# Reordering of the retention stage's prologue and first trips on the Pool, Activation and Vector queues

A Trainium2 kernel in raw Bass, reviewed for correctness before it was run.

## The reference

~~~python
import jax, jax.numpy as jnp
from jax import lax
import numpy as np
D_MODEL = 1024
BATCH = 1
SEQ = 1024
DEPTH = 2
DEC_BATCH = 8
DEC_SEQ = 8
PAST_LEN = 1024
PAGE_SIZE = 128
N_SB_LAYERS = (DEPTH + 1) // 2
N_RET_LAYERS = DEPTH // 2
H_A = 8
HD_A = 64
W_A = H_A * HD_A
SB_BIAS_INIT = -6.0
H_B = 4
DK_B = 128
DV_B = 128
F_B = H_B * DK_B
W_B = H_B * DV_B
H_C = 4
DK_C = 256
DV_C = 512
QK_C = H_C * DK_C
W_C = H_C * DV_C
W_EVEN_IN = 4 * W_A + 2 * F_B + 2 * W_B
W_EVEN_MIX = W_A + W_B
W_ODD_IN = 2 * QK_C + 2 * W_C
SPLITS_EVEN = (W_A, 2 * W_A, 3 * W_A, 4 * W_A, 4 * W_A + F_B, 4 * W_A + 2 * F_B, 4 * W_A + 2 * F_B + W_B)
SPLITS_ODD = (QK_C, 2 * QK_C, 2 * QK_C + W_C)
Q_BLOCK = 128
HGRN_CHUNK = 64
RET_CHUNK = 128
ROPE_BASE = 10000.0
NORM_EPS = 1e-6
kernel_name = 'stickbreak_hgrn2_retention_decoder_step'
def rms_norm(x, g=None):
    xf = x.astype(jnp.float32)
    y = xf * lax.rsqrt(jnp.mean(xf * xf, axis=-1, keepdims=True) + NORM_EPS)
    if g is not None:
        y = y * g.astype(jnp.float32)
    return y.astype(x.dtype)
def rotary(x, pos):
    half = x.shape[-1] // 2
    inv = 1.0 / (ROPE_BASE ** jnp.linspace(0.0, 1.0, half, dtype=jnp.float32))
    ang = pos[:, None] * inv[None, :]
    cos = jnp.cos(ang)[None, :, None, :]
    sin = jnp.sin(ang)[None, :, None, :]
    xf = x.astype(jnp.float32)
    x1, x2 = xf[..., :half], xf[..., half:]
    return jnp.concatenate([x1 * cos - x2 * sin, x2 * cos + x1 * sin], axis=-1)
def to_chunks(a, chunk):
    b, t, h, d = a.shape
    return a.reshape(b, t // chunk, chunk, h, d).transpose(1, 0, 3, 2, 4)
def from_chunks(a):
    n, b, h, c, d = a.shape
    return a.transpose(1, 0, 3, 2, 4).reshape(b, n * c, h, d)
def sb_attend(q, k, v, qpos, kpos, bias):
    scale = q.shape[-1] ** -0.5
    z = jnp.einsum('bqhd,bkhd->bhqk', q.astype(jnp.float32), k.astype(jnp.float32)) * scale
    z = z + bias.astype(jnp.float32)[None, :, None, None]
    mask = (kpos[None, :] < qpos[:, None])[None, None]
    log_keep = jnp.where(mask, jax.nn.log_sigmoid(-z), 0.0)
    log_between = lax.cumsum(log_keep, axis=3, reverse=True) - log_keep
    w = jnp.where(mask, jnp.exp(jax.nn.log_sigmoid(z) + log_between), 0.0)
    return jnp.einsum('bhqk,bkhd->bqhd', w, v.astype(jnp.float32))
def sb_prompt(q, k, v, bias):
    b, t, h, d = q.shape
    nb = t // Q_BLOCK
    q_blocks = q.reshape(b, nb, Q_BLOCK, h, d).transpose(1, 0, 2, 3, 4)
    kpos = jnp.arange(t)
    qpos_blocks = kpos.reshape(nb, Q_BLOCK)
    o = lax.map(lambda a: sb_attend(a[0], k, v, a[1], kpos, bias), (q_blocks, qpos_blocks))
    return o.transpose(1, 0, 2, 3, 4).reshape(b, t, h, d)
def gla_chunk_scan(q, k, v, log_f, s0, chunk):
    mask = jnp.tril(jnp.ones((chunk, chunk), dtype=bool))[None, None, :, :, None]
    def step(S, inp):
        qc, kc, vc, gc = inp
        bcum = jnp.cumsum(gc, axis=2)
        o_inter = jnp.einsum('bhtk,bhkv->bhtv', qc * jnp.exp(bcum), S)
        diff = bcum[:, :, :, None, :] - bcum[:, :, None, :, :]
        decay = jnp.exp(jnp.where(mask, diff, -jnp.inf))
        scores = jnp.einsum('bhtk,bhsk,bhtsk->bhts', qc, kc, decay)
        o_intra = jnp.einsum('bhts,bhsv->bhtv', scores, vc)
        blast = bcum[:, :, -1, :]
        S_new = jnp.exp(blast)[..., None] * S + jnp.einsum('bhsk,bhsv->bhkv', kc * jnp.exp(blast[:, :, None, :] - bcum), vc)
        return S_new, o_inter + o_intra
    S_fin, o = lax.scan(step, s0, (to_chunks(q, chunk), to_chunks(k, chunk), to_chunks(v, chunk), to_chunks(log_f, chunk)))
    return from_chunks(o), S_fin
def retention_chunk_scan(q, k, v, log_gamma, s0, chunk):
    idx = jnp.arange(chunk, dtype=jnp.float32)
    rel = idx[:, None] - idx[None, :]
    causal = rel >= 0
    intra_decay = jnp.exp(jnp.where(causal[None], rel[None] * log_gamma[:, None, None], -jnp.inf))
    q_decay = jnp.exp((idx[None, :] + 1.0) * log_gamma[:, None])[None, :, :, None]
    k_decay = jnp.exp((chunk - 1.0 - idx[None, :]) * log_gamma[:, None])[None, :, :, None]
    chunk_decay = jnp.exp(chunk * log_gamma)[None, :, None, None]
    def step(S, inp):
        qc, kc, vc = inp
        o_inter = jnp.einsum('bhtk,bhkv->bhtv', qc, S) * q_decay
        scores = jnp.einsum('bhtk,bhsk->bhts', qc, kc) * intra_decay[None]
        o_intra = jnp.einsum('bhts,bhsv->bhtv', scores, vc)
        S_new = chunk_decay * S + jnp.einsum('bhsk,bhsv->bhkv', kc * k_decay, vc)
        return S_new, o_inter + o_intra
    S_fin, o = lax.scan(step, s0, (to_chunks(q, chunk), to_chunks(k, chunk), to_chunks(v, chunk)))
    return from_chunks(o), S_fin
def even_mixer(h, w_in, w_out, qg, kg, sbb, lb, og, s0, past_k, past_v, chunk):
    f32 = jnp.float32
    b, t, _ = h.shape
    qa, ka, va, ga, qb, fb, ib, gb = jnp.split(h @ w_in, SPLITS_EVEN, axis=-1)
    qa = rms_norm(qa.reshape(b, t, H_A, HD_A), qg)
    ka = rms_norm(ka.reshape(b, t, H_A, HD_A), kg)
    va = va.reshape(b, t, H_A, HD_A)
    if past_k is None:
        oa = sb_prompt(qa, ka, va, sbb)
    else:
        p = past_k.shape[1]
        keys = jnp.concatenate([past_k, ka.astype(past_k.dtype)], axis=1)
        vals = jnp.concatenate([past_v, va.astype(past_v.dtype)], axis=1)
        oa = sb_attend(qa, keys, vals, p + jnp.arange(t), jnp.arange(p + t), sbb)
    fb32 = fb.astype(f32).reshape(b, t, H_B, DK_B)
    lb = lb.reshape(H_B, DK_B)
    log_f = jnp.log(lb + (1.0 - lb) * jax.nn.sigmoid(fb32))
    k_b = (1.0 - lb) * jax.nn.sigmoid(-fb32)
    q_b = jax.nn.silu(qb.astype(f32)).reshape(b, t, H_B, DK_B)
    v_b = ib.astype(f32).reshape(b, t, H_B, DV_B)
    ob, s_new = gla_chunk_scan(q_b, k_b, v_b, log_f, s0, chunk)
    ob = rms_norm(ob, og)
    mix = jnp.concatenate([oa.reshape(b, t, W_A) * jax.nn.silu(ga.astype(f32)),
                           ob.reshape(b, t, W_B) * jax.nn.silu(gb.astype(f32))], axis=-1)
    return mix.astype(h.dtype) @ w_out, ka, va, s_new
def odd_mixer(h, pos, w_in, w_out, s0, chunk):
    f32 = jnp.float32
    b, t, _ = h.shape
    q, k, v, g = jnp.split(h @ w_in, SPLITS_ODD, axis=-1)
    q = rotary(q.reshape(b, t, H_C, DK_C), pos)
    k = rotary(k.reshape(b, t, H_C, DK_C), pos) * (DK_C ** -0.5)
    v = v.astype(f32).reshape(b, t, H_C, DV_C)
    log_gamma = jnp.log1p(-jnp.exp2(-5.0 - jnp.arange(H_C, dtype=f32)))
    o, s_new = retention_chunk_scan(q, k, v, log_gamma, s0, chunk)
    o = rms_norm(o).reshape(b, t, W_C) * jax.nn.silu(g.astype(f32))
    return o.astype(h.dtype) @ w_out, s_new
def setup_inputs(seed: int = 0) -> dict:
    key = jax.random.key(seed)
    ks = jax.random.split(key, 17)
    f32 = jnp.float32
    n_pages = PAST_LEN // PAGE_SIZE
    n_used = DEC_BATCH * n_pages
    n_pool = (5 * n_used + 3) // 4
    nrm = jax.random.normal
    x_prompt = nrm(ks[0], (BATCH, SEQ, D_MODEL), f32)
    x_sample = nrm(ks[1], (DEC_BATCH, DEC_SEQ, D_MODEL), f32)
    cache_k = nrm(ks[2], (N_SB_LAYERS, n_pool, PAGE_SIZE, H_A, HD_A), f32)
    cache_v = nrm(ks[3], (N_SB_LAYERS, n_pool, PAGE_SIZE, H_A, HD_A), f32)
    page_table = jax.random.permutation(ks[4], n_pool)[:n_used].reshape(DEC_BATCH, n_pages).astype(jnp.int32)
    state_hgrn = 0.5 * nrm(ks[5], (N_SB_LAYERS, DEC_BATCH, H_B, DK_B, DV_B), f32)
    state_ret = 0.5 * nrm(ks[6], (N_RET_LAYERS, DEC_BATCH, H_C, DK_C, DV_C), f32)
    norm_g = 1.0 + 0.1 * nrm(ks[7], (DEPTH, D_MODEL), f32)
    w_in_even = nrm(ks[8], (N_SB_LAYERS, D_MODEL, W_EVEN_IN), f32) * D_MODEL ** -0.5
    w_out_even = nrm(ks[9], (N_SB_LAYERS, W_EVEN_MIX, D_MODEL), f32) * W_EVEN_MIX ** -0.5
    q_norm_g = 1.0 + 0.1 * nrm(ks[10], (N_SB_LAYERS, HD_A), f32)
    k_norm_g = 1.0 + 0.1 * nrm(ks[11], (N_SB_LAYERS, HD_A), f32)
    sb_logit_bias = SB_BIAS_INIT + 0.1 * nrm(ks[16], (N_SB_LAYERS, H_A), f32)
    hgrn_lower_bounds = 0.5 * nrm(ks[12], (N_SB_LAYERS + 1, F_B), f32)
    hgrn_out_norm_g = 1.0 + 0.1 * nrm(ks[13], (N_SB_LAYERS, DV_B), f32)
    w_in_odd = nrm(ks[14], (N_RET_LAYERS, D_MODEL, W_ODD_IN), f32) * D_MODEL ** -0.5
    w_out_odd = nrm(ks[15], (N_RET_LAYERS, W_C, D_MODEL), f32) * W_C ** -0.5
    return {'x_prompt': x_prompt, 'x_sample': x_sample, 'cache_k': cache_k, 'cache_v': cache_v,
            'page_table': page_table, 'state_hgrn': state_hgrn, 'state_ret': state_ret,
            'norm_g': norm_g, 'w_in_even': w_in_even, 'w_out_even': w_out_even,
            'q_norm_g': q_norm_g, 'k_norm_g': k_norm_g, 'sb_logit_bias': sb_logit_bias,
            'hgrn_lower_bounds': hgrn_lower_bounds,
            'hgrn_out_norm_g': hgrn_out_norm_g, 'w_in_odd': w_in_odd, 'w_out_odd': w_out_odd}
def reference(x_prompt, x_sample, cache_k, cache_v, page_table, state_hgrn, state_ret, norm_g,
              w_in_even, w_out_even, q_norm_g, k_norm_g, sb_logit_bias, hgrn_lower_bounds,
              hgrn_out_norm_g, w_in_odd, w_out_odd):
    f32 = jnp.float32
    bp, tp, _ = x_prompt.shape
    bs, ts, _ = x_sample.shape
    past_len = page_table.shape[1] * cache_k.shape[2]
    pos_p = jnp.arange(tp, dtype=f32)
    pos_s = past_len + jnp.arange(ts, dtype=f32)
    lower_bounds = jnp.cumsum(jax.nn.softmax(hgrn_lower_bounds.astype(f32), axis=0), axis=0)
    yp, ys = x_prompt, x_sample
    k_p, v_p, k_s, v_s, hg_p, hg_s, rt_p, rt_s = [], [], [], [], [], [], [], []
    for layer in range(DEPTH):
        e = layer // 2
        hp = rms_norm(yp, norm_g[layer])
        hs = rms_norm(ys, norm_g[layer])
        if layer % 2 == 0:
            wts = (w_in_even[e], w_out_even[e], q_norm_g[e], k_norm_g[e], sb_logit_bias[e],
                   lower_bounds[e], hgrn_out_norm_g[e])
            past_k = jnp.take(cache_k[e], page_table, axis=0).reshape(bs, past_len, H_A, HD_A)
            past_v = jnp.take(cache_v[e], page_table, axis=0).reshape(bs, past_len, H_A, HD_A)
            s0p = jnp.zeros((bp, H_B, DK_B, DV_B), f32)
            op, kn, vn, sn = even_mixer(hp, *wts, s0p, None, None, HGRN_CHUNK)
            os_, kn2, vn2, sn2 = even_mixer(hs, *wts, state_hgrn[e].astype(f32), past_k, past_v, ts)
            k_p.append(kn.astype(cache_k.dtype)); v_p.append(vn.astype(cache_v.dtype))
            k_s.append(kn2.astype(cache_k.dtype)); v_s.append(vn2.astype(cache_v.dtype))
            hg_p.append(sn.astype(state_hgrn.dtype)); hg_s.append(sn2.astype(state_hgrn.dtype))
        else:
            s0p = jnp.zeros((bp, H_C, DK_C, DV_C), f32)
            op, sn = odd_mixer(hp, pos_p, w_in_odd[e], w_out_odd[e], s0p, RET_CHUNK)
            os_, sn2 = odd_mixer(hs, pos_s, w_in_odd[e], w_out_odd[e], state_ret[e].astype(f32), ts)
            rt_p.append(sn.astype(state_ret.dtype)); rt_s.append(sn2.astype(state_ret.dtype))
        yp = yp + op
        ys = ys + os_
    return (yp, ys, jnp.stack(k_p), jnp.stack(v_p), jnp.stack(k_s), jnp.stack(v_s),
            jnp.stack(hg_p), jnp.stack(hg_s), jnp.stack(rt_p), jnp.stack(rt_s))
_drawn_inputs = setup_inputs
def setup_inputs(seed=0):
    import zlib
    import numpy as np
    out = dict(_drawn_inputs(seed))
    spreads = {}
    factors = {'q_norm_g': 64.0, 'sb_logit_bias': 64.0, 'cache_k': 8.0, 'cache_v': 8.0}
    for name, (base, spread) in spreads.items():
        noise = np.random.default_rng([zlib.crc32(name.encode()), seed]).standard_normal(out[name].shape)
        drawn = base * np.exp(spread * noise) if base else spread * noise
        out[name] = __import__('jax').numpy.asarray(drawn.astype(out[name].dtype))
    for name, factor in factors.items():
        out[name] = (out[name] * factor).astype(out[name].dtype)
    return out
~~~

## The kernel before

This version passed the check below.

Parts that the change does not touch are left out, as marked.

~~~python
from contextlib import ExitStack, contextmanager
from dataclasses import dataclass
import numpy as np
import concourse.bass as bass
from concourse import mybir
F32 = mybir.dt.float32
F32R = mybir.dt.float32r
I32 = mybir.dt.int32
ACT = mybir.ActivationFunctionType
ALU = mybir.AluOpType
AX_X = mybir.AxisListType.X
P = 128
D = 1024
KD = D // P
TP = 1024
NS, LS = 8, 8
TS = NS * LS
T = TP + TS
NT = TP // P + 1
HA, DA = 8, 64
WA = HA * DA
HB, DB = 4, 128
WB = HB * DB
HC, DK, DV = 4, 256, 512
WC = HC * DV
PAGE = 128
NPAGE = 8
W_EVEN = 4 * WA + 4 * WB
W_ODD = 2 * HC * DK + 2 * WC
EPS = 1e-6
MASKED = -1e30
CAP = 60.0
WBLK = 256
GROUPS = [(0, 364), (364, 362), (726, 362)]
# ... lines 35 to 52 left out
UNITS = {"norm": NT, "copy": NT, "silu_tm": NT, "silu": 12, "plain": 12, "rotary": 12}
BY_VECTOR = ("norm", "copy", "rotary")
BY_TOKEN = ("norm", "copy", "silu_tm")
NSLOT = 4
NBANK = 6
NSTAGE = 3
NX = 4
# ... lines 60 to 66 left out
class Ahead:
    N, NQ, NV = 4 * T + 2 * T + 2 * D, 3, 3
    def __init__(self, nc, ctx, q_fm, k_fm, v_tm, tables, weight):
        sem = lambda n: nc.alloc_semaphore(f"ahead_{n}")
        self.place = ctx.enter_context(nc.sbuf_tensor("ahead_place", [P, self.N], F32))
        self.k_dec = ctx.enter_context(nc.sbuf_tensor("ahead_k_dec", [P, HC], F32))
        self.raw = ctx.enter_context(nc.sbuf_tensor("ahead_raw", [P, 2, D], F32))
# ... lines 74 to 96 left out
    def load(self, sp):
# ... lines 98 to 100 left out
        for dst, src in ((ident, tables[:, 0:P]), (flat(decay), tables[:, P:5 * P]), (self.k_dec[:], tables[:, 15 * P:])):
            sp.dma_start(dst, src).then_inc(self.table_in, 16)
        for n in range(3):
            for dst, src in ((q, q_fm), (k, k_fm)):
                sp.dma_start(dst[:, n], by_head(src)[0][0, :, n]).then_inc(self.qk_in[n], 16)
            sp.dma_start(v[:, n], v_tm[n * P:n * P + P, 0:DV]).then_inc(self.v_in[n], 16)
            if n == 0:
                for dst, src in zip(self.samples(s1), (q_fm, k_fm)):
                    sp.dma_start(dst, by_head(src)[1].rearrange("h p j t -> p h j t")).then_inc(self.smp_qk, 16)
                sp.dma_start(v_s, v_tm[TP:T].rearrange("t (h n) -> t h n", n=DV)).then_inc(self.smp_v, 16)
        sp.dma_start(flat(q_dec), tables[:, 5 * P:9 * P]).then_inc(self.q_dec_in, 16)
        for r in range(2):
# ... lines 113 to 120 left out
def project_in_now(nc, tag, ahead, x_of, gain_dram, weight, segments, consts, qk_gain_dram=None):
    with nc.cleanup_on_exit(), ExitStack() as ctx:
        sb = lambda n, s, d=F32: ctx.enter_context(nc.sbuf_tensor(f"{tag}_{n}", s, d))
        sem = lambda n: nc.alloc_semaphore(f"{tag}_{n}")
        even = tag == "even"
        out = None if even else OutFirst(*_held.pop("out0"))
        bank = [ctx.enter_context(nc.psum_tensor(f"{tag}_bank{i}", [P, 512], F32)) for i in range(NBANK)]
        turn = [ctx.enter_context(nc.psum_tensor(f"{tag}_turn{i}", [P, 4, P], F32)) for i in range(2)]
# ... lines 129 to 144 left out
        if even:
            stage_fm = sb("stage_fm", [P, 2, T])
            negative = _held["negative"] = nc.dram_tensor("sig_neg_fm", (WB, T), F32).ap()
# ... lines 148 to 155 left out
        else:
# ... lines 157 to 167 left out
            NRAW = KD // 2
# ... lines 169 to 190 left out
        NBLK = 2 * sum(n for _, n, _ in segments)
        NCONST = 16 * (4 if even else 2)
# ... lines 193 to 220 left out
        def _(sp):
# ... lines 222 to 239 left out
            else:
# ... lines 241 to 253 left out
                for t in range(2, NT):
                    load_mix(t)
                    if t in (3, 4):
                        load_raw(0, t - 3)
                sp.dma_start(cos, consts["cos"]).then_inc(table_in, 16)
                sp.dma_start(sin, consts["sin"]).then_inc(table_in, 16)
                for half in range(2):
                    sp.wait_ge(w_split, half + 1)
# ... lines 262 to 278 left out
        def _(pool):
            def split_slot(turn_of_slots, slot):
                for half in range(2):
# ... lines 282 to 287 left out
                    pool.wait_ge(w_hi_done, 2 * NSLOT * turn_of_slots + 2 * slot + half + 1)
                    nc.gpsimd.tensor_tensor(lo, r, hi.bitcast(F32), ALU.subtract).then_inc(w_split, 1)
            def load_residual(t):
                if t >= 2:
# ... lines 292 to 295 left out
            if not even:
                for c in range(1, KD, 2):
# ... lines 298 to 303 left out
                    pool.wait_ge(odd_hi, c // 2 + 1)
                    nc.gpsimd.tensor_tensor(ow_lo[:, c, :], r, hi.bitcast(F32), ALU.subtract).then_inc(odd_split, 1)
                for t in range(2, NT):
                    load_residual(t)
# ... lines 308 to 453 left out
        def _(act):
# ... lines 455 to 544 left out
            def split_hi(t):
# ... lines 546 to 549 left out
                nc.scalar.copy(m_hi[:, t % 2, :, 0:r], mix[:, t % 2, :, 0:r]).then_inc(m_hi_done, 1)
            def round_weights(c):
                act.wait_ge(oraw_in[c % NRAW], 16 * (c // NRAW) + 16)
                nc.scalar.copy(ow_hi[:, c, :], oraw[:, c % NRAW, :]).then_inc(even_hi, 1)
# ... lines 554 to 603 left out
        def _(dve):
# ... lines 605 to 608 left out
            def gain_and_split(t):
                r = rows_of(t)
                for k in range(2):
                    dve.wait_ge(hi_done, 2 * t + k + 1)
                    for c in range(4 * k, 4 * k + 4):
                        ins = dve.scalar_tensor_tensor(h_lo[:, c, t * P:t * P + r], turn[k][:, c % 4, 0:r], gain[:, c:c + 1],
                                                       h_hi[:, c, t * P:t * P + r].bitcast(F32), ALU.mult, ALU.subtract)
                    ins.then_inc(lo_done, 1)
                    if t == NT - 1:
# ... lines 618 to 621 left out
            def dve_unit(kind, at, it, sub, u, norm_segments):
                s, j = divmod(u, 6)
                r = rows_of(u) if kind in BY_TOKEN else P
                src = bank[(at["unit"] + sub * UNITS[kind] + u) % NBANK]
# ... lines 626 to 638 left out
                if kind == "norm":
# ... lines 640 to 650 left out
                    dve.tensor_tensor(heads(stage_tm[0:r, slot, :]), heads(head_n[0:r, two, :]),
                                      qk_gain[0:r, norm_segments, :].unsqueeze(1).to_broadcast([r, HA, DA]), ALU.mult).then_inc(staged, 1)
                elif kind == "copy":
                    dve.wait_ge(full, this)
                    dve.wait_ge(left_tm[slot], slot_left)
                    dve.tensor_copy(stage_tm[0:r, slot, :], src[0:r, :]).then_inc(freed[0], 1)
                elif j % 2 == 1:
                    g0, gn = GROUPS[j // 2]
                    scale = 1.0 if at["fm"] < HC else DK ** -0.5
# ... lines 660 to 669 left out
                    if j == 1:
                        dve.wait_ge(left_fm[s], it * 48 + 48 * (at["fm"] // 2) + 16)
                    dve.tensor_tensor(stage_rot[:, s, 0, g0:g0 + gn], rot[:, 0, 0:gn], rot[:, 2, 0:gn], ALU.subtract).then_inc(staged, 1)
                    dve.tensor_tensor(stage_rot[:, s, 1, g0:g0 + gn], rot[:, 3, 0:gn], rot[:, 1, 0:gn], ALU.add).then_inc(staged, 1)
            def scale(t):
# ... lines 675 to 681 left out
            def split_lo(t):
# ... lines 683 to 685 left out
                dve.wait_ge(m_hi_done, t + 1)
                dve.tensor_tensor(lo, mix[:, t % 2, :, 0:r], hi.bitcast(F32), ALU.subtract).then_inc(m_split, 1)
            def split_weights(c):
                dve.wait_ge(even_hi, c // 2 + 1)
                dve.tensor_tensor(ow_lo[:, c, :], oraw[:, c % NRAW, :], ow_hi[:, c, :].bitcast(F32), ALU.subtract).then_inc(even_split, 1)
            def add(t):
                r = rows_of(t)
# ... lines 693 to 709 left out
            else:
                split_lo(0)
                split_weights(0)
                split_lo(1)
                for c in range(2, KD, 2):
                    split_weights(c)
                dve.wait_ge(const_in, NCONST)
                split_lo(2)
# ... lines 718 to 732 left out
                gain_and_split(NT - 1)
                dve.wait_ge(table_in, 32)
                dve.wait_ge(y_left[0], 16 * (NT // 2 + 1))
            norm_segments = 0
# ... lines 737 to 743 left out
class Pages:
    def __init__(self, nc, ctx, cache_k, cache_v, page_table):
        sb = lambda n, s, d=F32: ctx.enter_context(nc.sbuf_tensor(n, s, d))
# ... lines 747 to 750 left out
        self.table_in = nc.alloc_semaphore("table_in")
        self.k_in = [[nc.alloc_semaphore(f"k_in{i}{g}") for g in range(NPAGE)] for i in range(2)]
        self.v_in = [nc.alloc_semaphore(f"v_in{i}") for i in range(2)]
        self.page_table = page_table
        self.cache_k, self.cache_v = (c.rearrange("g t h d -> g t (h d)") for c in (cache_k, cache_v))
    def load_table(self, sp):
        sp.dma_start(self.table[:], self.page_table.rearrange("(a b) n -> a (b n)", a=1)).then_inc(self.table_in, 16)
        sp.wait_ge(self.table_in, 16)
    def load(self, sp, step, keys):
        i = step % 2
# ... lines 761 to 766 left out
class FirstHead:
    NM = 7
    def __init__(self, nc, ctx, q_fm, sig_fm, neg_fm, bounds, masks):
        sb = lambda n, s, d=F32: ctx.enter_context(nc.sbuf_tensor(f"first_{n}", s, d))
        sem = lambda n: nc.alloc_semaphore(f"first_{n}")
# ... lines 772 to 811 left out
def attend_prompt(nc, q_tm, k_tm, v_tm, gate_fm, bias_dram, mix_fm, consts, pages, first):
    with nc.cleanup_on_exit(), ExitStack() as ctx:
        sb = lambda n, s, d=F32: ctx.enter_context(nc.sbuf_tensor(f"ap_{n}", s, d))
        sem = lambda n: nc.alloc_semaphore(f"ap_{n}")
        NQ = 512
        NZ, NX, ND, NW = 6, 6, 5, 3
        z = [ctx.enter_context(nc.psum_tensor(f"ap_z{i}", [P, NQ], F32)) for i in range(NZ)]
        o = [ctx.enter_context(nc.psum_tensor(f"ap_o{i}", [P, NQ], F32)) for i in range(2)]
# ... lines 820 to 838 left out
        NSTEP = len(steps)
# ... lines 840 to 855 left out
        NPAIR = HA // 2
# ... lines 857 to 881 left out
        def _(pool):
            with pool.Fori(0, NPAIR) as p:
                for i in range(NSTEP):
# ... lines 885 to 890 left out
                    nc.gpsimd.tensor_tensor(k_lo[:, m, lo:NQ], sums[:, i % NX, lo:NQ], k_hi[:, m, lo:NQ].bitcast(F32),
                                            ALU.subtract).then_inc(carry_split, 1)
        @block.tensor
        def _(pe):
# ... lines 895 to 987 left out
        def _(dve):
# ... lines 989 to 994 left out
            with dve.Fori(0, NPAIR) as p:
# ... lines 996 to 1000 left out
                for i in range(4):
                    hi = turned_to(qk_hi, i).bitcast(F32)
                    dve.wait_ge(turn_hi, 4 * p + i + 1)
                    dve.scalar_tensor_tensor(turned_to(qk_lo, i), turn[i], DA ** -0.5 if i < 2 else 1.0, hi,
                                             ALU.mult, ALU.subtract).then_inc(turn_read, 1)
                dve.wait_ge(bias_held, p + 1)
                def cap(i):
# ... lines 1008 to 1045 left out
def attend_samples(nc, q_tm, k_tm, v_tm, gate_fm, bias_dram, mix_fm, consts, pages, first):
    with nc.cleanup_on_exit(), ExitStack() as ctx:
        sb = lambda n, s, d=F32: ctx.enter_context(nc.sbuf_tensor(f"as_{n}", s, d))
        sem = lambda n: nc.alloc_semaphore(f"as_{n}")
        ps = lambda n, s: ctx.enter_context(nc.psum_tensor(f"as_{n}", s, F32))
        HP = HA // 2
        ROWS, NU = HA * LS, 2 * NPAGE
        PAST = NPAGE * PAGE
        ALL = PAST + LS
# ... lines 1055 to 1087 left out
        NFIRST, NCONST = 16 * 5, 16 * 5
        NTURN = NS // 4
# ... lines 1090 to 1210 left out
        TURNED = 2 * NU + 2 * 4
# ... lines 1212 to 1271 left out
        def _(dve):
# ... lines 1273 to 1282 left out
            def sums(it, i):
# ... lines 1284 to 1298 left out
                dve.wait_ge(soft_step, 4 * n + 4)
                dve.scalar_tensor_tensor(k[:], k[:], -1.0, s[:], ALU.mult, ALU.subtract).then_inc(keep_step, 1)
                yield
                dve.wait_ge(keep_step, 4 * n + 3)
# ... lines 1303 to 1323 left out
            for it in range(NTURN):
                if it == NTURN - 1:
                    dve.wait_ge(first.ab_in, 16)
                    for i in range(2):
                        dve.tensor_tensor(first.diff[:, i, :], first.ab[:, 1 - i, :], first.ab[:, i, :], ALU.subtract).then_inc(first.prep, 1)
                parts = iter(())
                for i in range(2):
# ... lines 1331 to 1356 left out
def hgrn_now(nc, first, q_fm, sig_fm, neg_fm, v_tm, gate_fm, out_gain, state_in, state_prompt, state_samples, mix_fm, consts):
    with nc.cleanup_on_exit(), ExitStack() as ctx:
        sb = lambda n, s, d=F32: ctx.enter_context(nc.sbuf_tensor(f"hg_{n}", s, d))
        two = lambda n, s: [sb(f"{n}{i}", s) for i in range(2)]
        four = lambda n, s: [sb(f"{n}{h}", s) for h in range(HB)]
        sem = lambda n: nc.alloc_semaphore(f"hg_{n}")
        ps = lambda n, s: ctx.enter_context(nc.psum_tensor(f"hg_{n}", s, F32))
        NM, NCH, NG = first.NM, TP // P, 2
        NLEV, NPICK, NSAMPLE, APART = NM + 1, 6, 4, 4
# ... lines 1366 to 1397 left out
        NCONST = 16 * 4
# ... lines 1399 to 1623 left out
        def _(pe):
            def level(h, i):
                if i == 0:
                    pe.wait_ge(k_done, h + 1)
                    pe.wait_ge(q_in[h], 16)
                elif i == 1:
                    pe.wait_ge(qd_done, h + 1)
                else:
# ... lines 1632 to 1634 left out
                if i < NPICK:
# ... lines 1636 to 1638 left out
                    for c in range(NCH + 1 if i < NSAMPLE else NCH):
                        for g in range(4 if c < NCH else 2):
                            tok = slice(c * P + 32 * g, c * P + 32 * g + 32)
                            mm = pe.matmul(near[n % 2][32 * g:32 * g + 32, c, :], lhs[:, tok], rhs[:, tok], start=True, stop=True,
                                           skip_group_check=True, tile_position=(0, 32 * g))
                elif i == NPICK:
                    if h:
                        pe.wait_ge(far_read, 3 * h)
# ... lines 1647 to 1733 left out
def retention_out(nc, ahead, q_fm, k_fm, v_tm, g_tm, state_in, state_prompt, state_samples, mix_fm, consts, weight, x_of, y_of):
    with nc.cleanup_on_exit(), ExitStack() as ctx:
        sb = lambda n, s, d=F32: ctx.enter_context(nc.sbuf_tensor(f"rt_{n}", s, d))
        sem = lambda n: nc.alloc_semaphore(f"rt_{n}")
        ps = lambda n, s: ctx.enter_context(nc.psum_tensor(f"rt_{n}", s, F32))
        NCH, J, R = TP // P, DK // P, DV // P
        NGRP, SEQS = 2, NS // 2
        ROWS = SEQS * LS
        NSTEP = HC * NCH
        NQ, NV = ahead.NQ, ahead.NV
# ... lines 1744 to 1752 left out
        k_dec_s = table_s[:, HC * TS + NS:]
        q, k, v, decay, q_dec, ident, scm, v_s, s1_odd, qd, qd_s = ahead.in_retention()
        q_dec_s, k_dec = sb("q_dec_s", [P, HC, TS]), ahead.k_dec
        eps, pick = sb("eps", [P, 1]), sb("pick", [P, ROWS])
# ... lines 1757 to 1774 left out
        y_r, raw_r = y_rest[:].bitcast(F32R), raw[:].bitcast(F32R)
        vs_hi, vs_lo = (raw_r[0:TS, r:r + 2, :].rearrange("t a n -> t (a n)").rearrange("t (h n) -> t h n", h=HC) for r in (0, 2))
        raw_of = lambda h, r: raw[:, r, :] if h else y[3 + r]
        ks_hi, ks_lo = (y_r[0:TS, t - 2, :].rearrange("t (h j n) -> t h j n", h=HC, j=J) for t in (7, 8))
        q_s, k_s = ahead.samples(s1_odd)
        table_in, const_in, smp_qk, smp_v, stacked = ahead.table_in, sem("const_in"), ahead.smp_qk, ahead.smp_v, [sem(f"stacked{s}") for s in range(NS)]
        stacked_k = [sem(f"stacked_k{s}") for s in range(NS)]
        qk_in, v_in, g_in = ahead.qk_in, ahead.v_in, [sem(f"g_in{i}") for i in range(NV)]
        s0_in, gs_in = [sem(f"s0_in{i}") for i in range(SEQS)], [sem(f"gs_in{i}") for i in range(NGRP)]
        raw_in, y_in = ahead.raw_in, [sem(f"y_in{t}") for t in range(NT)]
        first_sc, first_scm, first_kt, first_ks_hi, first_ks, first_vs_hi, first_vs = (
            sem(f"first_{n}") for n in ("sc", "scm", "kt", "ks_hi", "ks", "vs_hi", "vs"))
        table_s_in = sem("table_s_in")
        eps_set, picked, first_qd = sem("eps_set"), sem("picked"), sem("first_qd")
# ... lines 1789 to 1802 left out
        LEFT = 32 * (2 * WC // (2 * WBLK)) * NT // NSTAGE + 16
        NTABLE, NSTACK = 16 * 3, 16 * 3
# ... lines 1805 to 1833 left out
        def _(sp):
            def load_qk(n):
                h, c = divmod(n, NCH)
                for dst, src in ((q, q_cols), (k, k_cols)):
                    sp.dma_start(dst[:, n % NQ], src[h, :, c]).then_inc(qk_in[n % NQ], 16)
            def load_v(n):
                h, c = divmod(n, NCH)
                sp.dma_start(v[:, n % NV], v_rows[c * P:c * P + P, h]).then_inc(v_in[n % NV], 16)
            def load_g(n):
                h, c = divmod(n, NCH)
                sp.dma_start(g[:, n % NV], g_rows[c * P:c * P + P, h]).then_inc(g_in[n % NV], 16)
            def load_s0(n):
                h, c = divmod(n, NCH)
                sp.dma_start(s0[c % SEQS][:], state_in[c, h].rearrange("(j k) v -> k j v", k=P)).then_inc(s0_in[c % SEQS], 16)
            def load_gs(h, grp):
# ... lines 1849 to 1856 left out
            def store_samples(m):
                h, c = divmod(m, NCH)
                sp.wait_ge(s1_done, J * (m + 1))
                sp.dma_start(state_samples[c, h].rearrange("(j k) v -> k j v", k=P), s1[m % 2]).then_inc(s1_left[m % 2], 16)
# ... lines 1861 to 1867 left out
            for n in range(NSTEP):
                h, c = divmod(n, NCH)
                if n + NQ < NSTEP:
                    sp.wait_ge(kt_done, n + 1)
# ... lines 1872 to 1910 left out
                    sp.wait_ge(w_split_d, R // 2 * (h + 1))
                    sp.wait_ge(w_split_p, R // 2 * (h + 1))
                    load_raw(h + 1)
            store_samples(NSTEP - 1)
            for h, t in outs[-NT:]:
                sp.wait_ge(added, 2 * out_of[h, t] + 2)
                sp.dma_start(y_of(t), y[t][0:rows_of(t)]).then_inc(y_left, 16)
            sp.wait_ge(state_left, 16 * HC)
            for i in range(2):
                sp.wait_ge(s1_left[i], 16 * NSTEP // 2)
            sp.wait_ge(y_left, 16 * NT)
        @block.gpsimd
        def _(pool):
            def split_weights(h):
                for r in range(1, R, 2):
                    pool.wait_ge(w_rounded, R * h + r + 1)
                    nc.gpsimd.tensor_tensor(w_lo[:, r, :], raw_of(h, r), w_hi[:, r, :].bitcast(F32), ALU.subtract).then_inc(w_split_p, 1)
            def stack_keys(seq):
                rows, grp = slice(seq * LS, seq * LS + LS), seq // SEQS
                for part, ks in enumerate((ks_hi, ks_hi, ks_lo)):
                    pool.dma_start(k_stack[stack_rows(seq, part), grp].bitcast(F32), ks[rows].bitcast(F32)).then_inc(stacked_k[seq], 16)
            for n in range(NSTEP):
                h, c = divmod(n, NCH)
                if c:
                    pool.wait_ge(qk_in[n % NQ], 32 * (n // NQ) + 32)
                    if n >= 2:
                        pool.wait_ge(o_done, unit_of["step", n - 2] + 1)
                    nc.gpsimd.tensor_tensor(qd[:, n % 2], q[:, n % NQ], q_dec[:, h].unsqueeze(1).to_broadcast([P, J, P]),
                                            ALU.mult).then_inc(qd_done, 1)
                pool.wait_ge(v_rounded, n + 1)
                nc.gpsimd.tensor_tensor(v_lo[:, n % 2], v[:, n % NV], v_hi[:, n % 2].bitcast(F32), ALU.subtract).then_inc(v_split, 1)
                if n == 0:
                    pool.wait_ge(first_ks_hi, HC)
                    pool.wait_ge(first_ks, HC)
                    stack_keys(0)
                    pool.wait_ge(table_in, NTABLE)
                    pool.wait_ge(const_in, 16)
                    pool.wait_ge(ahead.q_dec_in, 16)
                    pool.wait_ge(smp_qk, 32)
                    nc.gpsimd.tensor_tensor(qd_s, q_s, q_dec_s[:].unsqueeze(2).to_broadcast([P, HC, J, TS]), ALU.mult).then_inc(first_qd, 1)
                    for s in range(SEQS):
                        at = s * (ROWS + LS)
                        nc.gpsimd.tensor_copy(pick[:, s * LS:s * LS + LS], ident[:, at:at + LS]).then_inc(picked, 1)
                elif n < NS:
                    stack_keys(n)
                if n == 1:
                    split_weights(0)
                if n >= NCH and (n - 2) % NCH == 1 and n > NCH + 2:
                    split_weights((n - 3) // NCH)
        @block.tensor
        def _(pe):
            kt_s = lambda h: yp[h // 2][0:TS, h % 2 * DK:(h % 2 + 1) * DK].rearrange("t (j n) -> t j n", j=J)
            def product(out, m, v, more=False):
                for j, (a, b) in enumerate(((m[0], v[0]), (m[0], v[1]), (m[1], v[0]))):
                    mm = pe.matmul(out, a, b, start=(j == 0), stop=(j == 2 and not more))
                return mm
            def scores(n):
                pe.wait_ge(qk_in[n % NQ], 32 * (n // NQ) + 32)
                if n:
                    pe.wait_ge(kd_split, n)
                for j in range(J):
                    pe.matmul(sc, k[:, n % NQ, j], q[:, n % NQ, j], start=(j == 0), stop=(j == J - 1))
                for j in range(J):
                    mm = pe.transpose(kt[:, j], k[:, n % NQ, j], ident)
                mm.then_inc(kt_done, 1)
            def turn_out(m):
                pe.wait_ge(gated, m + 1)
# ... lines 1978 to 1986 left out
            def sample_outputs(h, grp):
# ... lines 1988 to 1992 left out
                for s in range(SEQS):
                    pe.matmul(out[s * ROWS:(s + 1) * ROWS, :], scm_s[rows, h, rows], v_s[rows, h], start=True, stop=False,
                              skip_group_check=True, tile_position=(grp * ROWS, s * ROWS))
                for j in range(J):
# ... lines 1997 to 2000 left out
            def sample_states(m):
                h, c = divmod(m, NCH)
                if m < NCH:
                    pe.wait_ge(stacked[m], NSTACK)
# ... lines 2005 to 2012 left out
            def product_out(h, t):
# ... lines 2014 to 2021 left out
                for half in range(2):
# ... lines 2023 to 2035 left out
                    mm.then_inc(full, 1)
            pe.wait_ge(table_in, NTABLE)
            scores(0)
            pe.wait_ge(smp_qk, 32)
# ... lines 2040 to 2049 left out
            for n in range(NSTEP):
                h, c = divmod(n, NCH)
                i, m = n % 2, unit_of["step", n]
                pe.wait_ge(scm_split, n + 1)
# ... lines 2054 to 2095 left out
        def _(act):
# ... lines 2097 to 2102 left out
            load_exp_ln(nc)
            def prepare(n):
                h, c = divmod(n, NCH)
                act.wait_ge(v_in[n % NV], 16 * (n // NV) + 16)
                if n >= 2:
# ... lines 2108 to 2122 left out
            def round_mix(m):
                kind, n = units[m]
                if kind == "step" and n >= 2:
                    act.wait_ge(full, 2 * out_of[(n - 2) // NCH, (n - 2) % NCH] + 2)
                elif kind == "samples" and n >= NGRP:
                    act.wait_ge(full, 2 * out_of[n // NGRP - 1, NT - 1] + 2)
                hi, _, src = parts_of(m)
                act.wait_ge(tr_done, m + 1)
                nc.scalar.copy(hi, src).then_inc(m_rounded, 1)
            def round_weights(h):
                for r in range(R):
                    if h and r < R - 1:
                        act.wait_ge(w_used, (R - 1) * (h - 1) + r + 1)
                    elif h:
                        act.wait_ge(full, 2 * out_of[h - 1, NCH - 1] + 2)
                    act.wait_ge(raw_in[r], 16 * (h + 1))
                    nc.scalar.copy(w_hi[:, r, :], raw_of(h, r)).then_inc(w_rounded, 1)
            def stack(seq):
                rows, grp = slice(seq * LS, seq * LS + LS), seq // SEQS
                for part, vs in enumerate((vs_hi, vs_lo, vs_hi)):
                    act.dma_start(v_stack[stack_rows(seq, part), grp].bitcast(F32), vs[rows].bitcast(F32)).then_inc(stacked[seq], 16)
            act.wait_ge(table_in, NTABLE)
            act.wait_ge(eps_set, 1)
            prepare(0)
            act.wait_ge(smp_v, 16)
            nc.scalar.copy(vs_hi, v_s).then_inc(first_vs_hi, 1)
            act.wait_ge(table_s_in, 16)
            for h in range(HC):
                act.wait_ge(first_kt, HC)
                src = yp[h // 2][0:TS, h % 2 * DK:(h % 2 + 1) * DK].rearrange("t (j n) -> t j n", j=J)
                nc.scalar.activation(ks_hi[:, h], src, ACT.Copy, scale=k_dec_s[:, h:h + 1]).then_inc(first_ks_hi, 1)
            prepare(1)
            act.wait_ge(first_vs_hi, 1)
            act.wait_ge(first_vs, 1)
            stack(0)
            for n in range(NSTEP):
                norm(unit_of["step", n])
                if n + 2 < NSTEP:
                    prepare(n + 2)
                if n + 1 < NS:
                    stack(n + 1)
                if n == 0:
                    round_weights(0)
                for m in turned_in(n):
                    round_mix(m)
                if n % SEQS == 2:
                    norm(unit_of["samples", n // SEQS])
                if n > NCH and n % NCH == 1:
                    round_weights(n // NCH)
            for m in turned_in(NSTEP):
                round_mix(m)
        @block.vector
        def _(dve):
            nc.vector.memset(eps[:], EPS).then_inc(eps_set, 1)
            def prepare(n):
                h, c = divmod(n, NCH)
                dve.wait_ge(kt_done, n + 1)
                if n >= 2:
                    dve.wait_ge(u_done, J * (n - 1))
                dve.tensor_tensor(scm[:, n % 2], sc, decay[:, h], ALU.mult).then_inc(scm_done, 1)
                dve.wait_ge(kd_rounded, n + 1)
                dve.scalar_tensor_tensor(kd_lo[:, n % 2], kt, k_dec[:, h:h + 1], kd_hi[:, n % 2].bitcast(F32),
                                         ALU.mult, ALU.subtract).then_inc(kd_split, 1)
                dve.wait_ge(scm_rounded, n + 1)
                dve.tensor_tensor(scm_lo[:, n % 2], scm[:, n % 2], scm_hi[:, n % 2].bitcast(F32), ALU.subtract).then_inc(scm_split, 1)
            def gate(m):
                kind, n = units[m]
                if kind == "step":
                    dve.wait_ge(g_in[n % NV], 16 * (n // NV) + 16)
                    silu = g[:, n % NV]
                else:
                    dve.wait_ge(gs_in[n % NGRP], 16 * SEQS * (n // NGRP + 1))
                    silu = g_s[:, n % NGRP]
                dve.wait_ge(rs_done, m + 1)
                dve.scalar_tensor_tensor(og[:, m % 2, :], o[m % 2][:], rs[:, m % 2:m % 2 + 1], silu, ALU.mult, ALU.mult).then_inc(gated, 1)
            def split_mix(m):
                hi, lo, src = parts_of(m)
                dve.wait_ge(m_rounded, m + 1)
                dve.tensor_tensor(lo, src, hi.bitcast(F32), ALU.subtract).then_inc(m_split, 1)
            def split_weights(h):
                for r in range(0, R, 2):
                    dve.wait_ge(w_rounded, R * h + r + 1)
                    dve.tensor_tensor(w_lo[:, r, :], raw_of(h, r), w_hi[:, r, :].bitcast(F32), ALU.subtract).then_inc(w_split_d, 1)
            def sample_states(m):
                h, c = divmod(m, NCH)
                dve.wait_ge(s0_in[c % SEQS], 16 * (m // SEQS + 1))
                if m == 1:
                    dve.wait_ge(first_qd, 1)
                if m >= 2:
                    dve.wait_ge(s1_left[m % 2], 16 * (m // 2))
                for j in range(J):
                    dve.wait_ge(us_done, J * m + j + 1)
                    dve.scalar_tensor_tensor(s1[m % 2][:, j], s0[c % SEQS][:, j], gamma[h] ** LS, u[j][:], ALU.mult, ALU.add).then_inc(s1_done, 1)
            def add(h, t):
                rows = rows_of(t)
                if h == 0:
                    dve.wait_ge(y_in[t], 16)
                for half in range(2):
                    cols = slice(half * 512, half * 512 + 512)
                    dve.wait_ge(full, 2 * out_of[h, t] + half + 1)
                    if h:
                        dve.wait_ge(added, 2 * out_of[h - 1, t] + half + 1)
                    if t == NT - 1:
                        dve.tensor_tensor(y[t][0:rows, cols], yp[half][rows:2 * rows, :], y[t][0:rows, cols], ALU.add).then_inc(summed, 1)
                        dve.wait_ge(summed, 2 * h + half + 1)
                    dve.tensor_tensor(y[t][0:rows, cols], yp[half][0:rows, :], y[t][0:rows, cols], ALU.add).then_inc(added, 1)
            dve.wait_ge(table_in, NTABLE)
            prepare(0)
            dve.wait_ge(first_vs_hi, 1)
            dve.tensor_tensor(vs_lo, v_s, vs_hi.bitcast(F32), ALU.subtract).then_inc(first_vs, 1)
            dve.wait_ge(table_s_in, 16)
            dve.wait_ge(first_sc, 1)
            dve.tensor_tensor(scm_s[:], u[0][0:TS, 0:HC * TS].rearrange("t (h s) -> t h s", h=HC), decay_s, ALU.mult).then_inc(first_scm, 1)
            for h in range(HC):
                src = yp[h // 2][0:TS, h % 2 * DK:(h % 2 + 1) * DK].rearrange("t (j n) -> t j n", j=J)
                dve.wait_ge(first_ks_hi, HC)
                dve.scalar_tensor_tensor(ks_lo[:, h], src, k_dec_s[:, h:h + 1], ks_hi[:, h].bitcast(F32),
                                         ALU.mult, ALU.subtract).then_inc(first_ks, 1)
            prepare(1)
            for n in range(NSTEP):
                h, c = divmod(n, NCH)
                if c == 0 and h:
                    dve.wait_ge(state_left, 16 * h)
                for j in range(J):
                    dve.wait_ge(u_done, J * n + j + 1)
                    if c == 0:
                        dve.tensor_copy(state[:, j], u[j][:]).then_inc(state_done, 1)
                    else:
                        dve.wait_ge(state_done, J * (n - 1) + j + 1)
                        dve.scalar_tensor_tensor(state[:, j], state[:, j], gamma[h] ** P, u[j][:], ALU.mult, ALU.add).then_inc(state_done, 1)
                gate(unit_of["step", n])
                if n + 2 < NSTEP:
                    prepare(n + 2)
                step_before, *samples_before = turned_in(n) or [None]
                if n:
                    split_mix(step_before)
                if n == 0:
                    split_weights(0)
                if n:
                    sample_states(n - 1)
                if n % SEQS == 2:
                    gate(unit_of["samples", n // SEQS])
                for x in outs_in(n):
                    add(*x)
                for m in samples_before:
                    split_mix(m)
                if n > NCH and n % NCH == 1:
                    split_weights(n // NCH)
            sample_states(NSTEP - 1)
            for n in range(NSTEP, NSTEP + 2):
                for m in turned_in(n) if n == NSTEP else ():
                    split_mix(m)
                for x in outs_in(n):
                    add(*x)
INPUTS = ["x_prompt", "x_sample", "cache_k", "cache_v", "page_table", "state_hgrn", "state_ret", "norm_g",
          "w_in_even", "w_out_even", "q_norm_g", "k_norm_g", "sb_logit_bias", "hgrn_lower_bounds",
          "hgrn_out_norm_g", "w_in_odd", "w_out_odd"]
OUTPUTS = {
    "y_prompt": (1, TP, D), "y_sample": (NS, LS, D),
    "k_prompt": (1, 1, TP, HA, DA), "v_prompt": (1, 1, TP, HA, DA),
    "k_sample": (1, NS, LS, HA, DA), "v_sample": (1, NS, LS, HA, DA),
    "hgrn_prompt": (1, 1, HB, DB, DB), "hgrn_sample": (1, NS, HB, DB, DB),
    "ret_prompt": (1, 1, HC, DK, DV), "ret_sample": (1, NS, HC, DK, DV),
}
def shape_tables():
    f = np.float32
    out = {"ident": np.eye(P, dtype=f)}
    pos = np.concatenate([np.arange(TP), np.tile(PAGE * NPAGE + np.arange(LS), NS)]).astype(f)
# ... lines 2291 to 2309 left out
    out["reset"] = np.tile(np.where(t < TP, t % P != 0, (t - TP) % LS != 0).astype(f), (P, 1))
# ... lines 2311 to 2324 left out
def build(nc, a, o, consts):
    dram = lambda n, s: nc.dram_tensor(n, s, F32).ap()
# ... lines 2327 to 2329 left out
    tm2 = lambda t: t.rearrange("a b t h d -> (a b t) (h d)")
    k_p, v_p, k_s, v_s = (tm2(o[n]) for n in ("k_prompt", "v_prompt", "k_sample", "v_sample"))
    x_p, x_s = (a[n].rearrange("b t d -> (b t) d") for n in ("x_prompt", "x_sample"))
    def split_tm(prompt, sample):
# ... lines 2334 to 2341 left out
    project_in(nc, "even", x_of, a["norm_g"][0].rearrange("(c p) -> p c", p=P), a["w_in_even"][0], [
        ("norm", 1, whole_tm(q_tm)), ("norm", 1, split_tm(k_p, k_s)), ("copy", 1, split_tm(v_p, v_s)),
        ("silu", 1, rows_fm(ga_fm)), ("silu", 1, rows_fm(qb_fm)), ("plain", 1, rows_fm(fb_fm)),
        ("copy", 1, whole_tm(ib_tm)), ("silu", 1, rows_fm(gb_fm))], consts, (a["q_norm_g"], a["k_norm_g"]))
    mix0 = dram("mix0", (WA + WB, T))
    attend(nc, q_tm, k_p, v_p, k_s, v_s, ga_fm, a["sb_logit_bias"], a["cache_k"][0], a["cache_v"][0], a["page_table"],
           mix0, consts)
    hgrn(nc, qb_fm, fb_fm, ib_tm, gb_fm, a["hgrn_lower_bounds"], a["hgrn_out_norm_g"][0], a["state_hgrn"][0],
# ... lines 2350 to 2365 left out
def make(nc, arrays):
    a = {n: nc.dram_tensor(f"in_{n}", arrays[f"in_{n}"].shape, mybir.dt.from_np(arrays[f"in_{n}"].dtype),
                           kind="ExternalInput").ap() for n in INPUTS}
    consts = {n[6:]: nc.dram_tensor(n, v.shape, mybir.dt.from_np(v.dtype), kind="ExternalInput").ap()
              for n, v in arrays.items() if n.startswith("table_")}
    o = {n: nc.dram_tensor(f"out_{n}", s, F32, kind="ExternalOutput").ap() for n, s in OUTPUTS.items()}
# ... lines 2372 to 2385 left out
~~~

## The change

The change shortens the start of `retention_out` by preparing the first two chunks before the one-off sample work. On Pool, the step preparation becomes a function, and `prepare(1)` runs ahead of the key stacking and the sample query scaling. On Vector, `prepare` is divided into `decay_scores` and `split_step`, so that the second chunk's scores are interleaved with the sample key split. Rounding and splitting the first head's output weights moves to later trips, as the other heads already do.

~~~diff
--- before.py
+++ after.py
@@ -1928,9 +1928,9 @@
             def stack_keys(seq):
                 rows, grp = slice(seq * LS, seq * LS + LS), seq // SEQS
                 for part, ks in enumerate((ks_hi, ks_hi, ks_lo)):
                     pool.dma_start(k_stack[stack_rows(seq, part), grp].bitcast(F32), ks[rows].bitcast(F32)).then_inc(stacked_k[seq], 16)
-            for n in range(NSTEP):
+            def prepare(n):
                 h, c = divmod(n, NCH)
                 if c:
                     pool.wait_ge(qk_in[n % NQ], 32 * (n // NQ) + 32)
                     if n >= 2:
@@ -1938,13 +1938,19 @@
                     nc.gpsimd.tensor_tensor(qd[:, n % 2], q[:, n % NQ], q_dec[:, h].unsqueeze(1).to_broadcast([P, J, P]),
                                             ALU.mult).then_inc(qd_done, 1)
                 pool.wait_ge(v_rounded, n + 1)
                 nc.gpsimd.tensor_tensor(v_lo[:, n % 2], v[:, n % NV], v_hi[:, n % 2].bitcast(F32), ALU.subtract).then_inc(v_split, 1)
+            prepare(0)
+            for n in range(NSTEP):
+                if n == 0:
+                    pool.wait_ge(table_in, NTABLE)
+                    prepare(1)
+                elif n > 1:
+                    prepare(n)
                 if n == 0:
                     pool.wait_ge(first_ks_hi, HC)
                     pool.wait_ge(first_ks, HC)
                     stack_keys(0)
-                    pool.wait_ge(table_in, NTABLE)
                     pool.wait_ge(const_in, 16)
                     pool.wait_ge(ahead.q_dec_in, 16)
                     pool.wait_ge(smp_qk, 32)
                     nc.gpsimd.tensor_tensor(qd_s, q_s, q_dec_s[:].unsqueeze(2).to_broadcast([P, HC, J, TS]), ALU.mult).then_inc(first_qd, 1)
@@ -1952,9 +1958,9 @@
                         at = s * (ROWS + LS)
                         nc.gpsimd.tensor_copy(pick[:, s * LS:s * LS + LS], ident[:, at:at + LS]).then_inc(picked, 1)
                 elif n < NS:
                     stack_keys(n)
-                if n == 1:
+                if n == 3:
                     split_weights(0)
                 if n >= NCH and (n - 2) % NCH == 1 and n > NCH + 2:
                     split_weights((n - 3) // NCH)
         @block.tensor
@@ -2160,12 +2166,12 @@
                 if n + 2 < NSTEP:
                     prepare(n + 2)
                 if n + 1 < NS:
                     stack(n + 1)
-                if n == 0:
-                    round_weights(0)
                 for m in turned_in(n):
                     round_mix(m)
+                if n == 1:
+                    round_weights(0)
                 if n % SEQS == 2:
                     norm(unit_of["samples", n // SEQS])
                 if n > NCH and n % NCH == 1:
                     round_weights(n // NCH)
@@ -2173,14 +2179,16 @@
                 round_mix(m)
         @block.vector
         def _(dve):
             nc.vector.memset(eps[:], EPS).then_inc(eps_set, 1)
-            def prepare(n):
+            def decay_scores(n):
                 h, c = divmod(n, NCH)
                 dve.wait_ge(kt_done, n + 1)
                 if n >= 2:
                     dve.wait_ge(u_done, J * (n - 1))
                 dve.tensor_tensor(scm[:, n % 2], sc, decay[:, h], ALU.mult).then_inc(scm_done, 1)
+            def split_step(n):
+                h, c = divmod(n, NCH)
                 dve.wait_ge(kd_rounded, n + 1)
                 dve.scalar_tensor_tensor(kd_lo[:, n % 2], kt, k_dec[:, h:h + 1], kd_hi[:, n % 2].bitcast(F32),
                                          ALU.mult, ALU.subtract).then_inc(kd_split, 1)
                 dve.wait_ge(scm_rounded, n + 1)
@@ -2226,20 +2234,23 @@
                         dve.tensor_tensor(y[t][0:rows, cols], yp[half][rows:2 * rows, :], y[t][0:rows, cols], ALU.add).then_inc(summed, 1)
                         dve.wait_ge(summed, 2 * h + half + 1)
                     dve.tensor_tensor(y[t][0:rows, cols], yp[half][0:rows, :], y[t][0:rows, cols], ALU.add).then_inc(added, 1)
             dve.wait_ge(table_in, NTABLE)
-            prepare(0)
-            dve.wait_ge(first_vs_hi, 1)
-            dve.tensor_tensor(vs_lo, v_s, vs_hi.bitcast(F32), ALU.subtract).then_inc(first_vs, 1)
+            decay_scores(0)
+            split_step(0)
             dve.wait_ge(table_s_in, 16)
             dve.wait_ge(first_sc, 1)
             dve.tensor_tensor(scm_s[:], u[0][0:TS, 0:HC * TS].rearrange("t (h s) -> t h s", h=HC), decay_s, ALU.mult).then_inc(first_scm, 1)
+            dve.wait_ge(first_vs_hi, 1)
+            dve.tensor_tensor(vs_lo, v_s, vs_hi.bitcast(F32), ALU.subtract).then_inc(first_vs, 1)
+            decay_scores(1)
             for h in range(HC):
+                if h == HC // 2:
+                    split_step(1)
                 src = yp[h // 2][0:TS, h % 2 * DK:(h % 2 + 1) * DK].rearrange("t (j n) -> t j n", j=J)
                 dve.wait_ge(first_ks_hi, HC)
                 dve.scalar_tensor_tensor(ks_lo[:, h], src, k_dec_s[:, h:h + 1], ks_hi[:, h].bitcast(F32),
                                          ALU.mult, ALU.subtract).then_inc(first_ks, 1)
-            prepare(1)
             for n in range(NSTEP):
                 h, c = divmod(n, NCH)
                 if c == 0 and h:
                     dve.wait_ge(state_left, 16 * h)
@@ -2251,16 +2262,17 @@
                         dve.wait_ge(state_done, J * (n - 1) + j + 1)
                         dve.scalar_tensor_tensor(state[:, j], state[:, j], gamma[h] ** P, u[j][:], ALU.mult, ALU.add).then_inc(state_done, 1)
                 gate(unit_of["step", n])
                 if n + 2 < NSTEP:
-                    prepare(n + 2)
+                    decay_scores(n + 2)
+                    split_step(n + 2)
                 step_before, *samples_before = turned_in(n) or [None]
                 if n:
                     split_mix(step_before)
-                if n == 0:
-                    split_weights(0)
                 if n:
                     sample_states(n - 1)
+                if n == 1:
+                    split_weights(0)
                 if n % SEQS == 2:
                     gate(unit_of["samples", n // SEQS])
                 for x in outs_in(n):
                     add(*x)
~~~

## The check

The check is the build for the chip, then a run in the instruction-level simulator with its race detector on. The run must end, and the outputs must be finite and agree with the reference within bounds. The ways it can end:

A. it passes
B. a data race: two accesses to the same memory (SBUF, PSUM or DRAM) that nothing orders, a PSUM bank conflict among them
C. a semaphore race: a wait that different increments can meet, or an increment or clear that is not ordered with a wait and can change what the wait sees
D. deadlock or hang: instructions wait on each other for ever, whether the build finds the cycle, the simulator stops, or the run times out
E. NaN or inf turns up in an output or on the way
F. wrong values: finite, but they differ from the reference by more than the check allows
G. a read of memory that was never written or still holds another tile's data, or an access out of bounds
H. the build refuses the kernel: no space, an operand or instruction that the hardware rules do not allow, or a check of the builder such as low-precision accumulation
I. the chip stops the program with an error

## The review, before the run

**Pool, `prepare(1)` (least trust).** For n = 1, `c` is 1, so it multiplies `q[:, n % NQ]` by `q_dec[:, h]` into `qd[:, 1]`.

- `q_dec` is written by `sp.dma_start(flat(q_dec), tables[:, 5 * P:9 * P]).then_inc(self.q_dec_in, 16)`.
- The old loop waited `pool.wait_ge(ahead.q_dec_in, 16)` in trip 0, and the first `qd` multiply came in trip 1, behind it.
- Now Pool runs `prepare(0)`, `wait_ge(table_in, NTABLE)`, `prepare(1)`, the `first_ks` waits, `stack_keys(0)`, and only then the `q_dec_in` wait.

The hoisted wait does not replace it. `NTABLE` is 48, which is exactly the three DMAs on `table_in`: `ident`, `decay` and `k_dec`. `q_dec` counts on its own semaphore.

The remaining waits before the multiply are these:
- `v_rounded` ≥ 1 leads through Activation's `prepare(0)` to `v_in[0]`, `table_in` and `eps_set`.
- `qk_in[1]` ≥ 32 covers the second chunk's q and k.

All of these loads are issued before the `q_dec` load, which follows the whole three-chunk loop in `Ahead.load`. Even queue order would not make them imply it. The DMA page of the Trainium skill says that only the completion semaphore shows that data has landed. No visible line orders the write before this read. Trip 0 has `c == 0` and reads no `q_dec`, and trips 2 onward come after the wait. The exposed access is this one multiply.

The SBUF is the `ahead_place` tensor, which is shared with an earlier phase. A too-early read could therefore get old finite data. Even if the DMA happens to land in time, a detector that follows semaphores sees an unordered write and read.

**Aliasing in `ahead_place`.** The sizes are q 768, k 768, v 1536, decay 512, q_dec 512, ident 128, scm 256, v_s 2048, s1_odd 1024, qd 512 and qd_s 512. They sum to 8576, which is `6T + 2D`. The earlier writes to `qd[:, 1]` and `scm[:, 1]` therefore need overwrite nothing else.

**Vector order.** `decay_scores(1)` needs `kt_done` ≥ 2, and `scores(1)` needs `kd_split` ≥ 1 from `split_step(0)`. `split_step(1)` needs Activation's `prepare(1)`, which follows `first_ks_hi` and reads `scm_done` ≥ 2. Nothing visible makes these depend on the remaining two `ks_lo` splits, so there is no cycle.

**`yp` reads.** `ks_lo` for h = 2 and 3 now runs after `split_step(1)`. The first output product into `yp` needs `w_split_d` and the mix split, both later on Vector, so those reads are still covered.

**`scm_s` and `vs_lo`.** `scm_s` still precedes `first_scm`. `vs_lo` still waits on `first_vs_hi`, and `stack(0)` waits on `first_vs`.

**Counts.** Pool runs `prepare` exactly once for each n: 0 and 1 up front, none in trip 1, then 2 onward. So `v_split` still gains `NSTEP`, and `qd_done` keeps its count and order. `first_ks` still reaches 4. `kd_split`, `scm_done` and `scm_split` still gain one per step in order.

**Weights of head 0.** Activation rounds at n = 1, Vector splits at n = 1 and Pool splits at n = 3. Later heads use 9, 9 and 11 for head 1, so the offsets match. Pool's `prepare(3)` needs `o_done` of step 1 and `v_rounded` ≥ 4 from Activation trip 1. Neither needs the first output product. Vector adds head 1's outputs only after its trip-9 split, so a two-trip lag is implied and no hang is seen. The hidden SP waits are the residual doubt.

**Shapes and numerics.** No operand, dtype or formula changes. No PSUM matmul flag changes. `sc` and `kt` reuse still goes through `kd_split`.

Chances: A 6%, B 84%, C 1%, D 4%, E 1%, F 2%, G 1%, H 1%, I 0%.

Forecast: B.

## The result

The version failed with a data race.

~~~text
RaceCondition: Single-core race (core 0)
READ(ahead_place) without proper synchronization with prior op WRITE(ahead_place) that updates ahead_q_dec_in to 16, but this READ only waited on ahead_q_dec_in >= 0 since its last clear or decrement (64 increments before that are not counted). The prior op is SDMA packets on HWDGE queue of SP (qSPDynamicHW) engines 0,1,2,3,4,5,6,7,8,9,10,11,12,13,14,15 (#346 on engine 0).
Prior Instruction I-9960 :  SP DMACopy out=[dt.float32@ahead_place_set+3584:[[8576, 128], [1, 512]]] in=[dt.float32@table_ret_p_set+640:[[1924, 128], [1, 512]]] queue=qSPDynamicHW mode=Copy oob_is_err=True cce_op=AluOpType.bypass single_packet=False ant_dge_precooked=True  update:S[ahead_q_dec_in]+=16
Current Instruction I-14865 :  PL TensorTensor wait:S[ahead_qk_in1]>=32 out=[dt.float32@ahead_place_set+6784:[[8576, 128], [1, 256]]] in=[dt.float32@ahead_place_set+256:[[8576, 128], [1, 256]], dt.float32@ahead_place_set+3584:[[8576, 128], [0, 2], [1, 128]]] op=AluOpType.mult  update:S[rt_qd]++1
~~~

## The repair

A later version passed the same check. Against the failing version:

~~~diff
--- before.py
+++ after.py
@@ -1937,27 +1937,27 @@
                         pool.wait_ge(o_done, unit_of["step", n - 2] + 1)
                     nc.gpsimd.tensor_tensor(qd[:, n % 2], q[:, n % NQ], q_dec[:, h].unsqueeze(1).to_broadcast([P, J, P]),
                                             ALU.mult).then_inc(qd_done, 1)
                 pool.wait_ge(v_rounded, n + 1)
                 nc.gpsimd.tensor_tensor(v_lo[:, n % 2], v[:, n % NV], v_hi[:, n % 2].bitcast(F32), ALU.subtract).then_inc(v_split, 1)
             prepare(0)
             for n in range(NSTEP):
                 if n == 0:
                     pool.wait_ge(table_in, NTABLE)
+                    pool.wait_ge(ahead.q_dec_in, 16)
                     prepare(1)
                 elif n > 1:
                     prepare(n)
                 if n == 0:
                     pool.wait_ge(first_ks_hi, HC)
                     pool.wait_ge(first_ks, HC)
                     stack_keys(0)
                     pool.wait_ge(const_in, 16)
-                    pool.wait_ge(ahead.q_dec_in, 16)
                     pool.wait_ge(smp_qk, 32)
                     nc.gpsimd.tensor_tensor(qd_s, q_s, q_dec_s[:].unsqueeze(2).to_broadcast([P, HC, J, TS]), ALU.mult).then_inc(first_qd, 1)
                     for s in range(SEQS):
                         at = s * (ROWS + LS)
                         nc.gpsimd.tensor_copy(pick[:, s * LS:s * LS + LS], ident[:, at:at + LS]).then_inc(picked, 1)
                 elif n < NS:
                     stack_keys(n)
                 if n == 3:
                     split_weights(0)
~~~

## Which parts matter

Each of these was run through the same check:

- only the part of the repair at lines 1946 to 1946 (from `prepare(1)`) of the failing version: passed the check
- only the part of the repair at lines 1954 to 1954 (from `pool.wait_ge(ahead.q_dec_in, 16)`) of the failing version: failed with a data race, as before

## Why

**The fault.** The new Pool prologue puts a reader of `q_dec` ahead of the wait that covers its load:

- `pool.wait_ge(table_in, NTABLE)`
- `prepare(1)`
- the `first_ks_hi` and `first_ks` waits, then `stack_keys(0)`
- `pool.wait_ge(const_in, 16)`
- `pool.wait_ge(ahead.q_dec_in, 16)`

In `prepare(1)`, `divmod(1, NCH)` gives `h` = 0 and `c` = 1, so `if c:` is true and Pool multiplies `q[:, n % NQ]` by `q_dec[:, h]` into `qd[:, n % 2]`.

Before the change, trip 0 skipped that multiply because `c` was 0, and passed the `q_dec_in` wait further down. Trip 1 was the first reader, so it followed the wait in Pool's program order. Although the wait stood just above the `qd_s` multiply, it was also what protected the `q_dec` reads of every later trip.

**The message.** The written range starts at element 3584. That is 768 (q) + 768 (k) + 1536 (v) + 512 (decay), so it is `q_dec`, and its length of 512 matches. The source offset 640 is `5 * P`, as in `sp.dma_start(flat(q_dec), tables[:, 5 * P:9 * P])`.

The reading instruction waits for `ahead_qk_in1` ≥ 32. With `32 * (n // NQ) + 32` and `NQ` = 3, slot 1 and value 32 mean n = 1. Its q operand at 256 is slot 1, and its `q_dec` operand at 3584 is head 0. This is the multiply of `prepare(1)`.

"only waited on ahead_q_dec_in >= 0" says that nothing the reader waited on carries the completion of that load. The hoisted `table_in` wait does not: `NTABLE` = 48 is the three loads of `ident`, `decay` and `k_dec`. The q, k and v loads of the first three chunks are issued before `q_dec`, on other semaphores.

**The repair.** The line that cures it is `pool.wait_ge(ahead.q_dec_in, 16)` inserted before `prepare(1)`. One DMA feeds that semaphore with 16, so the wait is for its full completion, and it stands in Pool's queue ahead of the first read. This is a real ordering between the write and the read.

The runs of parts decide it. The insertion alone, with the old wait still in its place, passed. Removing the old wait alone failed with the same race, as it must, since Pool then has no `q_dec_in` wait at all. The removal in the full repair deletes a wait that has become redundant.

The passing run with only the insertion keeps every other move of the change: the Vector reordering, the later rounding and splitting of head 0's weights, and the new Pool order. None of those moves is a fault that this check finds.

**Not settled.** The report shows a missing order, not that old bytes were read. Whether the outputs of the failing version would have matched the reference is not shown.

## On a chip

The missing order is real on a chip too: if the load has not landed, Pool scales head 0's second chunk of queries with old bytes of `ahead_place`, and part of the prompt output can be wrong, with nothing in the printed code to report it. This rests on the code and on the DMA page of the Trainium skill, by which only the full completion count shows that data has landed. How often it would happen is not shown; the load is issued well ahead in program order, so it may usually arrive in time.

## The review in hindsight

The review was right in cause, place and letter. The deciding step was to count the semaphore of the hoisted wait: "`NTABLE` is 48, which is exactly the three DMAs on `table_in`: `ident`, `decay` and `k_dec`. `q_dec` counts on its own semaphore." It then went through the reader's other waits, `v_rounded` and `qk_in[1]`, and found that none leads to the `q_dec` load.

It also saw why the old order was safe, since trip 0 has `c == 0` and the first read came in trip 1, behind the wait. That confined the exposure to "this one multiply", which is the instruction the tool reported.

The Vector reordering, the counts and the weight moves that it passed as safe were later borne out by the run with only the inserted wait. No flaw bears on the result.

## What to carry to other kernels

When work is hoisted over a wait on the same queue, list every operand of the moved instruction and find the semaphore that its own load raises. A wait can guard instructions in later trips as well as the one printed next to it. Hoisting a neighbouring wait is no substitute by itself: add up which DMAs make its number, and check whether that load is among them. Loads issued earlier on the same queue give no order either, because by the Trainium skill the same queue does not order DMAs, and the ordering to rely on is a DMA's own full completion count.
